# A change to a kernel

A Trainium2 kernel in raw Bass. Each change is traced through the code before it is run; then its result is given, and at the end why.

## The inputs

From the reference program:

~~~python
D_MODEL = 1024
BATCH = 1
SEQ = 512
DEPTH = 1
DEC_BATCH = 8
DEC_SEQ = 4
PAST_LEN = 1024
PAGE_SIZE = 128
GLA_HEADS = 4
GLA_DK = 64
GLA_DV = 128
GLA_GATE_RANK = 16
GLA_TAU = 16.0
GLA_CHUNK = 16
GLA_WIDTH = GLA_HEADS * GLA_DV
NSA_HEADS = 8
NSA_KV_GROUPS = 2
NSA_REP = NSA_HEADS // NSA_KV_GROUPS
NSA_DH = 64
NSA_WIDTH = NSA_HEADS * NSA_DH
KV_WIDTH = NSA_KV_GROUPS * NSA_DH
CMP_STRIDE = 16
CMP_LEN = 2 * CMP_STRIDE
SEL_BLOCK = 64
SEL_PER = SEL_BLOCK // CMP_STRIDE
SEL_TOP_N = 16
WINDOW = 512
Q_BLOCK = 64
D_FF = 2816
CONV_W = 3
RMS_EPS = 1e-6
BIG = 1e30
IN_SIZES = (GLA_HEADS * GLA_DK, GLA_HEADS * GLA_DK, GLA_WIDTH, GLA_GATE_RANK, GLA_WIDTH,
            NSA_WIDTH, KV_WIDTH, KV_WIDTH, KV_WIDTH, KV_WIDTH, KV_WIDTH, KV_WIDTH, 3 * NSA_HEADS)
D_IN = sum(IN_SIZES)
kernel_name = "hymba_gla_nsa_convffn_step"
~~~

The reference program's inputs, by name, type and shape:

~~~text
x_prompt: float32 [1, 512, 1024]
x_sample: float32 [8, 4, 1024]
cache_kv: float32 [1, 80, 128, 4, 2, 64]
cache_win: float32 [1, 8, 512, 2, 2, 64]
state_gla: float32 [1, 8, 4, 64, 128]
state_conv: float32 [1, 8, 2, 2816]
page_table: int32 [8, 8]
c_prompt: float32 [1, 1024]
c_sample: float32 [8, 1024]
norm1: float32 [1, 1024]
norm2: float32 [1, 1024]
w_ada: float32 [1, 1024, 6144]
b_ada: float32 [1, 6144]
w_in: float32 [1, 1024, 2856]
w_gla_a: float32 [1, 16, 256]
b_gla_a: float32 [1, 256]
gla_norm: float32 [1, 512]
q_norm: float32 [1, 64]
kc_norm: float32 [1, 64]
ks_norm: float32 [1, 64]
kw_norm: float32 [1, 64]
w_ck: float32 [1, 32, 64, 64]
w_cv: float32 [1, 32, 64, 64]
nsa_norm: float32 [1, 512]
w_out: float32 [1, 1024, 1024]
w_up: float32 [1, 1024, 2816]
w_gate: float32 [1, 1024, 2816]
conv_w: float32 [1, 3, 2816]
conv_b: float32 [1, 2816]
w_down: float32 [1, 2816, 1024]
~~~

## The kernel

This version passes the check below. Parts that the changes do not touch are left out, as marked.

~~~python
from contextlib import ExitStack
import numpy as np
import concourse.bass as bass
from concourse import mybir
F32 = mybir.dt.float32
I32 = mybir.dt.int32
F32R = mybir.dt.float32r
ALU = mybir.AluOpType
ACT = mybir.ActivationFunctionType
AX = mybir.AxisListType
P = 128
D = 1024
KD = D // P
SEQ = 512
NB = 8
TS = 4
NS = NB * TS
# ... lines 18 to 20 left out
TOK = SEQ + NS
HALF = TOK // 2
QT = SEQ // P
TILES = QT + 1
ROWS = [P] * QT + [NS]
# ... lines 26 to 32 left out
G = 2
R = 4
# ... lines 35 to 41 left out
DF = 2816
FT = DF // P
EPS = 1e-6
# ... lines 45 to 51 stand in the diff
ZW = Z_NG + 3 * G * R
PTW = 1664
STREAM = ([("a", n) for n in range(4)]
          + [("w", 0, 512), ("w", C_GA, 528), ("w", C_GV, 512),
# ... lines 56 to 59 left out
def projection_units():
    units = []
    for n, item in enumerate(STREAM):
        if item[0] == "a":
            continue
        c0, width = item[1], item[2]
        if c0 == 0:
            units += [("f", n, ("gqk", j), P * j, P) for j in range(4)]
        elif c0 == C_GA:
            units += [("f", n, ("ga", 0), 0, 16)] + [("f", n, ("gr", j), 16 + P * j, P) for j in range(4)]
        else:
# ... lines 71 to 82 stand in the diff
        cols[name] = (at, at + width)
        at += width
    return cols, at
CC, CW = constant_columns()
def constants():
    c = np.zeros((P, CW), np.float32)
    def put(name, a):
        a = np.asarray(a, np.float32)
        c[:a.shape[0], CC[name][0]:CC[name][0] + a.shape[1]] = a
    slope = 2.0 ** -np.arange(1, G * R + 1)
    p = np.arange(P)[:, None]
    put("ident", np.eye(P))
    gap = (SEQ - P + p) - np.arange(SEQ)[None]
    put("dist", np.where(gap >= 0, gap, 1000 * BIG))
    t = P * np.arange(QT)[None, :, None] + p[:, :, None]
    e = CST * np.arange(32)[None, None] + CMP - 1
    ok = (t >= e) & (np.arange(32) < NCP)
    put("cbias", np.where(ok[:, :, None], slope[None, None, :, None] * (t - e)[:, :, None], BIG).reshape(P, -1))
# ... lines 101 to 103 left out
    put("tri16", tri / TAU)
    b, s = np.arange(NS) // TS, np.arange(NS) % TS
    stri = (b[:, None] == b[None]) & (s[:, None] <= s[None])
    put("stri", stri)
    put("stri16", stri / TAU)
    put("pair", np.arange(P)[:, None] // 64 == np.arange(P)[None] // 64)
    row, turn_seq = np.arange(PR) % NS, np.arange(PR) // NS
    rs, rt = slope[row // TS][:, None], (row % TS)[:, None]
    put("sbias", rs * (PAST + rt - np.arange(PAST)[None]))
    col = np.arange(NS)
    its = SPT * np.arange(TURNS)[None, :, None] + turn_seq[:, None, None]
    seen = (col[None, None] // TS == its) & (col % TS <= rt[:, :, None])
    put("nbias", np.where(seen, rs[:, :, None] * (rt[:, :, None] - col % TS), BIG).reshape(PR, -1))
    d = WIN + rt - np.arange(WIN)[None]
    put("wbias", np.where(d <= WIN, rs * d, BIG))
    put("dcbias", rs * (PAST + rt - (CST * np.arange(NCS)[None] + CMP - 1)))
    g = np.arange(PR) // (R * TS)
    put("group", (g[:, None] == g[None]) & (row[:, None] % TS == row[None] % TS))
# ... lines 122 to 128 stand in the diff
    def __init__(self, eng, sem):
        self.eng, self.sem, self.base, self.n, self.i, self.per = eng, sem, 0, 0, None, 0
    def mark(self, ins):
        ins.then_inc(self.sem, 1)
        self.n += 1
    def settle(self):
        at = self.base + self.n
        self.eng.wait_ge(self.sem, at if self.i is None else self.i * self.per + at)
# ... lines 137 to 144 left out
def hybrid_layer(nc, A, out, cst):
    scr_gate = nc.dram_tensor("scr_gate", (SPT, G * R, TS, 3, TURNS), F32, kind="Internal").ap()
    with ExitStack() as ctx:
        def sb(name, shape, dt=F32):
            return ctx.enter_context(nc.sbuf_tensor(name, shape, dt))
        def sem(name):
            return ctx.enter_context(nc.semaphore(name))
        ctx.enter_context(nc.allow_non_contiguous_dma(reason="small gathers of gates and scalars"))
        twin = [ctx.enter_context(nc.psum_tensor(f"bank{n}", [P, 2, 512], F32)) for n in ("01", "23", "47", "56")]
        bank = [twin[n][:, h, :] for n, h in ((0, 0), (0, 1), (1, 0), (1, 1), (2, 0), (3, 0), (3, 1), (2, 1))]
# ... lines 155 to 165 left out
        with ExitStack() as scope:
            feat, ring, z, gr, qk, room, cs = [scope.enter_context(nc.sbuf_tensor(n, sh, F32)) for n, sh in shapes.items()]
# ... lines 168 to 185 left out
        def at(a, *shape, rows=P):
            n = 1
            for s in shape:
                n *= s
            v = room[0:rows, a:a + n]
            if len(shape) == 2:
                return v.rearrange("p (a b) -> p a b", b=shape[1])
            if len(shape) == 3:
                return v.rearrange("p (a b c) -> p a b c", b=shape[1], c=shape[2])
            return v
        def const(name, rows=P):
            return cs[0:rows, CC[name][0]:CC[name][1]]
# ... lines 198 to 204 left out
        ident, eps = const("ident"), const("eps")
        zf = z[:, :, :].rearrange("p a b -> p (a b)")
        rf = ring[:, :, :].rearrange("p a b -> p (a b)")
        cond, cexp = at(0, P, rows=SEQS * KD), at(1024, P, rows=SEQS * KD)
        frows = qk[0:20, :, :].rearrange("p a b -> p (a b)")[:, 0:DF]
        rows = at(9984, P, rows=74)
# ... lines 211 to 216 stand in the diff
        gqk = at(3328, 4, TOK)
        gaT = at(5504, TOK, rows=16)
        la, lt = at(6048, TILES, 256), at(7328, TILES, 256)
# ... lines 220 to 227 left out
        S = at(0, 2, DV)
# ... lines 229 to 244 left out
        ones = at(18432, P)
# ... lines 246 to 288 left out
        def down_tile(s, k):
            c = k // KD
            low, high = down_part(s, c)
            w = slice((k - PARTS[c][0]) * P, (k - PARTS[c][0] + 1) * P)
            return low[:, w], high[:, w]
        ld_cond, ld_rows, ld_const, ld_consts, ld_x, ld_frows, ld_small = map(
            sem, ("ld_cond", "ld_rows", "ld_const", "ld_consts", "ld_x", "ld_frows", "ld_small"))
        ld_place = [sem(f"ld_place{n}") for n in range(4)]
        cols_t, cols_ok, cexp_ok, csil_ok, cT_t, cT_ok, conv_t, conv_ok = map(
# ... lines 298 to 305 stand in the diff
        la_out, la_ok, lal_ok, lag_ok, b_out, dl_ok, ex_ok, glaq_ok = map(
            sem, ("la_out", "la_ok", "lal_ok", "lag_ok", "b_out", "dl_ok", "ex_ok", "glaq_ok"))
        dec_ok, keyc_ok, att_out, att_ok, o_out, o_ok = map(
            sem, ("dec_ok", "keyc_ok", "att_out", "att_ok", "o_out", "o_ok"))
        ld_s0, vm_ok, sg_out, sg_ok = map(sem, ("ld_s0", "vm_ok", "sg_out", "sg_ok"))
        gla_over, ld_wk, ld_wv = map(sem, ("gla_over", "ld_wk", "ld_wv"))
        st, st_y = sem("st"), sem("st_y")
        st_gla, st_gate = sem("st_gla"), sem("st_gate")
        cmp_pe, cmp_dve, cmp_act = map(sem, ("cmp_pe", "cmp_dve", "cmp_act"))
        cs_out, cs_ok, ce_ok, cp_ok, cpt_out, cpt_ok = map(
# ... lines 316 to 328 stand in the diff
        ld_d = [[sem(f"ld_d{k}{c}") for c in range(3)] for k in range(2)]
        w_high_ok, w_split, u_high_ok, u_split, d_high_ok, d_split = map(
            sem, ("w_high_ok", "w_split", "u_high_ok", "u_split", "d_high_ok", "d_split"))
        fh_ok, fl_ok, ah_ok, al_ok = map(sem, ("fh_ok", "fl_ok", "ah_ok", "al_ok"))
        y_ok, res_ok, a_ok = [[sem(f"{n}_ok{k}") for k in range(2)] for n in ("y", "res", "a")]
        y_out, yt_out = map(sem, ("y_out", "yt_out"))
        u_out, cv_ok, cvd_ok, gel_ok = map(sem, ("u_out", "cv_ok", "cvd_ok", "gel_ok"))
        ut_t, ut_ok = sem("ut_t"), sem("ut_ok")
        dve_steps, act_steps = sem("dve_steps"), sem("act_steps")
        ATT = [(r, br, t, g) for r in range(R) for br in range(2) for t in range(QT) for g in range(G)]
# ... lines 339 to 341 left out
            return (td_ok, sum(on_dve)) if on_dve[u] else (ta_ok, u + 1 - sum(on_dve))
        def pt_home(u):
            r, br, t, g = ATT[u]
# ... lines 345 to 356 stand in the diff
            return (fe_ok, 4 * turn + k // 2 + 1) if k % 2 else (feat_ok, 6 * turn + k // 2 + 1)
        def ada_bank(m):
            return bank[(4 if m < 4 else 2) + m % 2]
        def ada_rows(m):
            return arow[(0 if m < 4 else 2) + m % 2]
        def stream_slot(n):
            p = PLACE[n]
            return ring[:, p, :] if p < 2 else zf[:, (p - 2) * SLOT:(p - 1) * SLOT]
# ... lines 365 to 368 left out
        def unit_home(unit):
            kind, _, (name, j), _, width = unit
            if kind == "t":
                return z[0:ROWS[j], j, name:name + width]
# ... lines 373 to 394 left out
        def _(sp):
# ... lines 396 to 398 left out
            sp.dma_start(cond[KD:SEQS * KD, :], A["c_sample"].rearrange("s (k p) -> (s k) p", p=P)).then_inc(ld_cond, 16)
            sp.dma_start(cs[:, 0:FIRST], cst[:, 0:FIRST]).then_inc(ld_const, 16)
# ... lines 401 to 411 left out
            for n, item in enumerate(STREAM):
                former = [m for m in range(n) if PLACE[m] == PLACE[n]]
                if former:
                    sp.wait_ge(*DONE[former[-1]])
                c0, width = (item[1] * 512, 512) if item[0] == "a" else item[1:]
                sp.dma_start(stream_slot(n)[:, 0:KD * width].rearrange("p (k n) -> p k n", k=KD),
                             (w_ada if item[0] == "a" else w_in)[:, :, c0:c0 + width]).then_inc(loaded(n)[0], 16)
# ... lines 419 to 421 left out
                if n == 5:
# ... lines 423 to 432 left out
                    sp.dma_start(cs[:, FIRST:CW], cst[:, FIRST:CW]).then_inc(ld_consts, 16)
            sp.wait_ge(*DONE[-2])
# ... lines 435 to 466 left out
            sp.wait_ge(*DONE[-1])
            sp.wait_ge(st_gla, 32)
            for b in range(NB):
                load_keys(b)
                if b == 4:
                    sp.wait_ge(st, 16 * 12)
                    sp.wait_ge(mx_ok, KD)
                    sp.wait_ge(mgs_ok, 1)
# ... lines 475 to 531 left out
        def _(pool):
# ... lines 533 to 535 left out
            pool.wait_ge(feat_ok, 6)
# ... lines 537 to 540 left out
            for b in range(NB // 2):
                pool.tensor_scalar(vm[0][:, b, :], z[0:NS, QT, 0:H * DV], const("seqmask", NS)[:, b:b + 1], None,
                                   ALU.mult).then_inc(vm_ok, 1)
            pool.wait_ge(sg_out, 2)
            for b in range(NB // 2):
                pool.tensor_scalar(vm[1][:, b, :], z[0:NS, QT, 0:H * DV],
                                   const("seqmask", NS)[:, NB // 2 + b:NB // 2 + b + 1], None,
                                   ALU.mult).then_inc(vm_ok, 1)
            pool.wait_ge(o_ok, 2 * QT)
            pool.dma_start(out[6].rearrange("l b (p hh) d e -> (l b hh d) p e", p=2), S).then_inc(st_gla, 16)
            pool.wait_ge(gla_over, 1)
# ... lines 552 to 558 stand in the diff
                                       ALU.mult).then_inc(hb_ok, 1)
            pool.wait_ge(gate_ok, 1)
            for b in range(NB):
# ... lines 562 to 597 left out
        def _(pe):
# ... lines 599 to 604 left out
            flip(bank[1][:, 0:KD * SEQS], cexp, KD * SEQS).then_inc(cT_t, 1)
            def norm_columns(turn, first, last):
                for k in range(first, last):
                    if k == 5 or k == 6:
                        pe.wait_ge(mod_ok, k - 2)
# ... lines 610 to 620 left out
            def ada_group(m):
                n = STREAM.index(("a", m))
                pe.wait_ge(*loaded(n))
                w = stream_slot(n)[:, 0:KD * 512].rearrange("p (k n) -> p k n", k=KD)
                if m == 4:
                    pe.wait_ge(unit_act, EARLY // 2)
                    pe.wait_ge(unit_dve, EARLY // 2)
                if m >= 2:
                    pe.wait_ge(mod_ok, m - 1)
                for k in range(KD):
                    band = slice((k % 4) * BAND, (k % 4 + 1) * BAND)
                    last = pe.matmul(ada_bank(m)[band, :], cT[:, k, :], w[:, k, :],
                                     start=(k < 4), stop=(k >= 4), skip_group_check=True)
                last.then_inc(ada_out, 1)
            def ada_flip(m):
# ... lines 636 to 642 stand in the diff
                pe.wait_ge(*loaded(n))
                item = STREAM[n]
                w = stream_slot(n)[:, 0:KD * item[2]].rearrange("p (k n) -> p k n", k=KD)
# ... lines 646 to 652 stand in the diff
                                         w[:, k, 0:width], start=(k == 0), stop=(k == KD - 1))
                else:
                    for k in range(KD):
# ... lines 656 to 670 stand in the diff
            ada_flip(0)
            norm_transposes(0)
            for m in (2, 3):
# ... lines 674 to 679 left out
            for u in range(EARLY):
                unit_product(u)
                if u == 2:
                    pe.wait_ge(ld_frows, 48)
# ... lines 684 to 689 stand in the diff
            pe.wait_ge(ld_small, 80)
            pe.wait_ge(samp_ok, 2)
            pe.wait_ge(ld_consts, 16)
            for t in range(TILES):
                dst = bank[4 + t // 2][0:ROWS[t], (t % 2) * 256:(t % 2 + 1) * 256]
                pe.matmul(dst, gaT[:, t * P:t * P + ROWS[t]], wga[:, :], start=True, stop=False)
                last = pe.matmul(dst, const("tri", 1)[:, 0:ROWS[t]], bga[:, :], start=False, stop=True)
# ... lines 697 to 702 stand in the diff
                for t in range(QT):
                    pe.matmul(bank[4 + p][:, t * P:(t + 1) * P], la[:, t, p * P:(p + 1) * P], const("tri16"),
                              start=True, stop=True)
                last = pe.matmul(bank[6][:, p * NS:(p + 1) * NS], la[0:NS, QT, p * P:(p + 1) * P],
                                 const("stri16", NS), start=True, stop=True)
            last.then_inc(b_out, 1)
# ... lines 709 to 714 stand in the diff
                t, p, u = step // 2, step % 2, step % 2
                pe.wait_ge(keyc_ok, step + 1)
                for hh in range(2):
                    part = slice(hh * DK, (hh + 1) * DK)
                    for c in range(NCH):
                        pe.matmul(bank[4 + hh][:, c * CH:(c + 1) * CH], keyc[u][part, c, :],
                                  qe[part, p, t * P + c * CH:t * P + (c + 1) * CH], start=True, stop=True)
# ... lines 722 to 729 stand in the diff
                pe.wait_ge(att_ok, step + 1)
                if step >= 1:
                    pe.wait_ge(o_ok, step)
                for hh in range(2):
                    part, head = slice(hh * DK, (hh + 1) * DK), 2 * p + hh
                    v = z[:, t, head * DV:(head + 1) * DV]
                    dst = bank[6 + hh][:, 0:P]
                    pe.matmul(dst, att[:, u, hh, :], v, start=True, stop=(t == 0))
                    if t:
                        pe.matmul(dst, qg[part, p, t * P:(t + 1) * P], S[part, p, :], start=False, stop=True)
                for hh in range(2):
                    part, head = slice(hh * DK, (hh + 1) * DK), 2 * p + hh
# ... lines 742 to 744 left out
            for h in range(H):
                p, part = h // 2, slice((h % 2) * DK, (h % 2 + 1) * DK)
# ... lines 747 to 755 left out
            for h in range(H):
# ... lines 757 to 759 left out
                for b in range(NB):
                    last = pe.matmul(bank[4 + h % 2][:, p * NS + b * TS:p * NS + (b + 1) * TS], s0[part, b, p, :],
                                     qg[part, p, SEQ + b * TS:SEQ + (b + 1) * TS],
                                     start=False, stop=(b == NB - 1), skip_group_check=True)
# ... lines 764 to 770 left out
            for half in range(2):
                pe.wait_ge(vm_ok, NB // 2 * (half + 1))
                if half:
                    pe.wait_ge(sg_ok, 4)
                for h in range(H):
                    p, part = h // 2, slice((h % 2) * DK, (h % 2 + 1) * DK)
# ... lines 777 to 782 stand in the diff
            ada_flip(11)
            pe.wait_ge(gla_over, 1)
            pe.wait_ge(unit_act, 15)
            pe.wait_ge(unit_dve, 14)
# ... lines 787 to 795 left out
            for j, c in enumerate((Z_KC, Z_VC, Z_KS, Z_KW)):
# ... lines 797 to 805 left out
            pe.wait_ge(mod_ok, 12)
# ... lines 807 to 813 left out
            def fold(dst, raw):
# ... lines 815 to 823 left out
            for n, (kv, b) in enumerate(((1, 6), (0, 4))):
                pe.wait_ge(cmp_dve, n + 1)
                fold(lambda part: bank[b][part, 0:NCP], lambda g, h: praw[:, kv, g, h:h + NCP]).then_inc(cmp_pe, 1)
# ... lines 827 to 829 left out
            pe.matmul(bank[6][:, 0:NCP], const("pair"), ksq[:, 0:NCP], start=True, stop=True).then_inc(cmp_pe, 1)
# ... lines 831 to 870 left out
            def block_values(r):
                if r >= 2:
                    pe.wait_ge(osq_ok, r - 1)
# ... lines 874 to 876 left out
            def values(r, br):
# ... lines 878 to 881 left out
                for k in range(QT):
                    for g in range(G):
                        last = pe.matmul(bank[6 + r % 2][g * DH:(g + 1) * DH, k * P:SEQ],
                                         z[:, k, v0 + g * DH:v0 + (g + 1) * DH],
                                         pt[br][g][:, k * 384 + k * P:k * 384 + SEQ],
                                         start=False, stop=(br == 1 and k == QT - 1), skip_group_check=True)
                last.then_inc(pv_out, 1)
            scores(0)
            scores(1)
            for n in range(NU // 2):
# ... lines 892 to 894 left out
                if n % 8 == 0:
                    block_values(n // 8)
# ... lines 897 to 903 stand in the diff
            for r in range(R):
                last = pe.matmul(bank[4][:, :], ones, osq[r], start=(r == 0), stop=(r == R - 1))
            last.then_inc(ss_out, 1)
            pe.wait_ge(ov_ok, R)
            pe.wait_ge(s_ok, NU)
            for k, n in enumerate((2, 3, 5, 6)):
                for t in range(QT):
                    last = flip(bank[n][:, t * P:(t + 1) * P], z[:, t, k * P:(k + 1) * P])
                last.then_inc(mg_t, 1)
# ... lines 913 to 919 stand in the diff
                if w == 0:
                    pe.wait_ge(ld_k[slot][0], 64 * (q // 2 + 1))
                elif w == 3:
# ... lines 923 to 925 left out
                elif p >= PIECES + 2:
# ... lines 927 to 931 left out
            def band(s):
                return slice(s * NS, (s + 1) * NS)
            def sample_turn(u, following):
# ... lines 935 to 944 left out
                else:
                    pe.wait_ge(mx_ok, H)
                    pe.wait_ge(orr_ok, 1)
                    pe.wait_ge(mgs_ok, 1)
# ... lines 949 to 978 left out
                pe.matmul(bank[4][0:PR, 128:128 + NCS], const("group", PR), pc, start=True, stop=True).then_inc(da_pe, 1)
# ... lines 980 to 1023 left out
            pe.wait_ge(mxq_ok, 1)
# ... lines 1025 to 1098 left out
        def _(act_eng):
# ... lines 1100 to 1112 left out
            def norm(turn):
                first = 3 * KD * turn
                a.wait_ge(feat_ok, 6 * turn + 1)
                for k in range(1, KD, 2):
                    a.wait_ge(xn_t, 9 * turn + k + 1 + (k > 4))
                    a.activation(feat[:, k, 0:SEQ], norm_bank(k)[:, :], ACT.Identity, bias=mod[:, first + k, 0:1],
# ... lines 1119 to 1121 left out
            norm_roots(0)
            norm(0)
            def unit_out_of_bank(n):
# ... lines 1125 to 1132 stand in the diff
                steps.link(a.activation(v, la[0:rows_, tiles, :], ACT.Abs))
# ... lines 1134 to 1139 stand in the diff
                                   (ebl, bT[:, :, P - 1:SEQ:P], 1.0), (efac, efac, 1.0),
                                   (ebs, tail[:, :, TS - 1::TS], 1.0)):
                last = a.activation(dst, src, ACT.Exp, scale=sign)
            last.then_inc(ex_ok, 1)
            a.wait_ge(glaq_ok, 1)
            def decays(step):
                t, p, u = step // 2, step % 2, step % 2
                if step >= 2:
                    a.wait_ge(keyc_ok, step - 1)
# ... lines 1149 to 1155 left out
            unit_out_of_bank(EARLY + 2)
            for step in range(2 * QT):
                if step + 2 < 2 * QT:
# ... lines 1159 to 1164 stand in the diff
            a.wait_ge(unit_dve, 14)
            for t in range(TILES):
                m = ROWS[t]
# ... lines 1168 to 1170 left out
                for j, c in enumerate((Z_KS, Z_KW)):
# ... lines 1172 to 1177 left out
            for r in range(R):
                a.wait_ge(q_t, r + 1)
                a.activation(qT[:, r, 0:SEQ], bank[4 + r][:, :], ACT.Copy, scale=qgain[:, 0:1]).then_inc(qT_ok, 1)
# ... lines 1181 to 1207 left out
            def transposed(n):
                for u in (2 * n, 2 * n + 1):
# ... lines 1210 to 1213 left out
                    if u >= 16 and (u % 8) < 4:
                        a.wait_ge(pv_out, u // 8 - 1)
                    a.activation(pt_home(u), bank[4 + u % 2][:, 0:(t + 1) * P].rearrange("p (k c) -> p k c", c=P),
                                 ACT.Copy).then_inc(ta_ok, 1)
            def out_squares(r):
                a.wait_ge(ov_ok, r + 1)
                a.activation(osq[r], bank[6 + r % 2][:, :], ACT.Square).then_inc(osq_ok, 1)
# ... lines 1221 to 1228 left out
            a.wait_ge(ss_out, 1)
            root(orr, bank[4][:, :], 1.0 / (G * R * DH)).then_inc(orr_ok, 1)
            def rounded_features(turn, first, last):
                for k in range(first, min(last, KD)):
                    a.wait_ge(*(normed(1, k) if turn else (mx_ok, k + 1)))
                    a.activation(rounded(qk[:, k, 0:SEQ]), feat[:, k, 0:SEQ], ACT.Copy).then_inc(fh_ok, 1)
                if last > KD:
                    a.wait_ge(*((feat_ok, 12) if turn else (mx_ok, KD + 2)))
                    a.activation(rounded(qk[:, :, SEQ:TOK]), feat[:, :, SEQ:TOK], ACT.Copy).then_inc(fh_ok, 1)
            def piece(p):
                a.wait_ge(dt_out, p + 1)
                a.activation(piece_home(p), bank[piece_bank(p)][:, :], ACT.Copy).then_inc(dt_act, 1)
            def sample_turn(u, following):
# ... lines 1242 to 1255 left out
                a.activation(dpt[:, 0:8, :].rearrange("p (a k) n -> p a (k n)", a=2), wide[:, :, :], ACT.Copy).then_inc(da_act, 1)
                pieces(22, PIECES)
            a.wait_ge(pv_out, 2 * R)
# ... lines 1259 to 1269 left out
            for n in range(KD):
                a.wait_ge(ld_w[n % 2], 48 * (n // 2 + 1))
                behind(a, y_out, n - 1)
                a.activation(rounded(w_high[n % 2]), w_raw[n % 2], ACT.Copy).then_inc(w_high_ok, 1)
            def rounded_up(n):
                for j in range(2):
                    a.wait_ge(ld_u[n % 2][j], 16 * (n // 2 + 1))
                    a.activation(rounded(u_high[n % 2][j]), u_low[n % 2][j], ACT.Copy).then_inc(u_high_ok, 1)
# ... lines 1278 to 1299 left out
            def rounded_act(n):
                a.wait_ge(a_ok[n % 2], n // 2 + 1)
                a.activation(rounded(act_high(n)), act[:, n, :], ACT.Copy).then_inc(ah_ok, 1)
            def rounded_down(n):
                for c in range(3):
                    low, high = down_part(n % 2, c)
                    a.wait_ge(ld_d[n % 2][c], 16 * (n // 2 + 1))
                    a.activation(rounded(high), low, ACT.Copy).then_inc(d_high_ok, 1)
# ... lines 1308 to 1318 left out
        def _(v):
# ... lines 1320 to 1334 left out
            v.tensor_copy(cT[:, :, 0:SEQS],
                          bank[1][:, 0:KD * SEQS].rearrange("p (s k) -> p k s", k=KD)).then_inc(cT_ok, 1)
# ... lines 1337 to 1341 left out
            def norm(turn):
                first = 3 * KD * turn
                v.wait_ge(mod_ok, 4 if turn == 0 else 12)
# ... lines 1345 to 1347 left out
                for k in range(0, KD, 2):
                    v.wait_ge(xn_t, 9 * turn + k + 1 + (k > 4))
                    v.tensor_scalar(feat[:, k, 0:SEQ], norm_bank(k)[:, :], gain[:, k, 0:1], mod[:, first + k, 0:1],
                                    ALU.mult, ALU.add).then_inc(feat_ok, 1)
                v.wait_ge(xn_t, 9 * turn + 6)
                src = bank[6][:, 0:KD * NS].rearrange("p (k b t) -> p k b t", k=KD, t=TS)
                dst = per_seq(feat[:, :, SEQ:TOK])
                v.tensor_tensor(dst, src, spread(gain[:, :, 1:SEQS], TS), ALU.mult).then_inc(feat_ok, 1)
                v.wait_ge(feat_ok, 6 * turn + 5)
                v.tensor_tensor(dst, dst, spread(mod[:, first:first + KD, 1:SEQS], TS), ALU.add).then_inc(feat_ok, 1)
            def ada_row_out(m):
                v.wait_ge(ada_out, m + 1)
                v.tensor_copy(ada_rows(m), ada_bank(m)[:, :]).then_inc(ada_row, 1)
            def mod_group(m):
                v.wait_ge(ada_t, m + 1)
                v.tensor_tensor(mod[:, 4 * m:4 * m + 4, :],
                                ada_bank(m)[:, 0:4 * SEQS].rearrange("p (e c) -> p e c", c=SEQS),
                                spread(cols[:, 16 + 4 * m:20 + 4 * m], SEQS), ALU.add).then_inc(mod_ok, 1)
            def unit_out_of_bank(n):
                home = unit_home(UNITS[n])
                v.wait_ge(unit_out, n + 1)
                v.tensor_copy(home, unit_bank(n)[0:home.shape[0], 0:home.shape[-1]]).then_inc(unit_dve, 1)
# ... lines 1370 to 1376 left out
            for n in range(1, EARLY, 2):
                unit_out_of_bank(n)
# ... lines 1379 to 1385 stand in the diff
                if n == 9:
                    v.wait_ge(samp_out, 2)
                    v.tensor_copy(gaT[:, SEQ:TOK], bank[6][0:16, 0:NS])
                    v.tensor_copy(gr[:, :, SEQ:TOK],
                                  bank[6][:, NS:5 * NS].rearrange("p (j n) -> p j n", j=4)).then_inc(samp_ok, 1)
# ... lines 1391 to 1396 left out
            for j, (m, tiles) in enumerate(((P, slice(0, QT)), (NS, slice(QT, TILES)))):
# ... lines 1398 to 1427 left out
            def chunk_keys(step):
                t, p, u = step // 2, step % 2, step % 2
                v.wait_ge(dec_ok, step + 1)
# ... lines 1431 to 1437 left out
            for step in range(2 * QT):
                t, p, u = step // 2, step % 2, step % 2
                v.wait_ge(att_out, step + 1)
# ... lines 1441 to 1445 left out
                v.wait_ge(o_out, step + 1)
# ... lines 1447 to 1492 left out
            for t in range(TILES):
                m = ROWS[t]
                src = z[0:m, t, Z_Q:Z_KC].rearrange("p (g r d) -> p g r d", g=G, r=R)
                dst = qn[0:m, t, :].rearrange("p (r g d) -> p g r d", g=G, r=R)
                rs = sq[0:m, t, 0:8].rearrange("p (g r) -> p g r", g=G)
                v.tensor_tensor(dst, src, spread(rs, DH), ALU.mult).then_inc(qn_ok, 1)
# ... lines 1499 to 1559 left out
            def block_weights(t):
# ... lines 1561 to 1575 left out
                steps.mark(v.tensor_tensor(s, s, among(const("cmask")[:, t * 32:(t + 1) * 32], G * R), ALU.mult))
# ... lines 1577 to 1585 left out
                              bank[4 + t % 2][:, 0:2 * P].rearrange("p (g n) -> p g n", g=2)).then_inc(cpt_ok, 1)
            def biased(n):
                for u in (2 * n, 2 * n + 1):
# ... lines 1589 to 1595 stand in the diff
                                           ALU.add, ALU.min, smn[:, u % 8:u % 8 + 1]).then_inc(s_ok, 1)
            def gated(n):
                r, br, t, _ = ATT[2 * n]
# ... lines 1599 to 1606 left out
            def transposed(n):
                for u in (2 * n, 2 * n + 1):
# ... lines 1609 to 1612 left out
                    if u >= 16:
                        v.wait_ge(pv_out, u // 8 - 1)
                    v.tensor_copy(pt_home(u), bank[4 + u % 2][:, 0:(t + 1) * P].rearrange("p (k c) -> p k c", c=P)).then_inc(td_ok, 1)
            def out_columns(r):
                v.wait_ge(pv_out, 2 * r + 2)
                v.tensor_scalar(feat[:, H + r, 0:SEQ], bank[6 + r % 2][:, :], cols[:, 70 + r:71 + r], None,
                                ALU.mult).then_inc(ov_ok, 1)
# ... lines 1620 to 1628 left out
            for k, n in enumerate((2, 3, 5, 6)):
                v.wait_ge(mg_t, k + 1)
                v.tensor_tensor(feat[:, k, 0:SEQ], bank[n][:, :], gr[:, k, 0:SEQ], ALU.mult).then_inc(mx_ok, 1)
            v.wait_ge(orr_ok, 1)
# ... lines 1633 to 1639 stand in the diff
            link(v.memset(qbd, 0.0))
            v.wait_ge(ld_g, 16)
            def queries(u):
                for g in range(G):
                    part = slice(g * DH, (g + 1) * DH)
# ... lines 1645 to 1651 left out
            def raw_output(u):
                for g in range(G):
                    part, first = slice(g * DH, (g + 1) * DH), SEQ + u * SPT * TS
                    src = bank[u][part, 0:P].rearrange("p (s g r t) -> p s g r t", s=SPT, g=G, r=R)[:, :, g, :, :]
                    last = v.tensor_copy(feat[part, H:KD, first:first + SPT * TS].rearrange("p r (s t) -> p s r t", s=SPT), src)
                return last
            def sample_turn(u, following):
# ... lines 1659 to 1661 left out
                v.tensor_tensor(dwin[:, 0:WIN], bank[7][0:PR, :], const("wbias", PR), ALU.add).then_inc(da_dve, 1)
# ... lines 1663 to 1712 left out
                mine = gdec[:, :, u:u + 1]
# ... lines 1714 to 1741 left out
            v.tensor_tensor(sqs, feat[:, H:KD, SEQ:TOK], feat[:, H:KD, SEQ:TOK], ALU.mult).then_inc(mxq_ok, 1)
            link(v.tensor_tensor(feat[:, H:KD, SEQ:TOK], feat[:, H:KD, SEQ:TOK], spread(cols[:, 66 + H:66 + KD], NS), ALU.mult))
            v.wait_ge(mx_act, TILES + 3)
            v.tensor_tensor(feat[:, H:KD, SEQ:TOK], feat[:, H:KD, SEQ:TOK], among(ors, R), ALU.mult).then_inc(mx_ok, 2)
            def residual(first):
                gate = (2 + 3 * first) * KD
                for n in range(KD):
# ... lines 1749 to 1753 left out
                    v.tensor_tensor(per_seq(yT[:, s, SEQ:TOK]), per_seq(span[s][:, SEQ:TOK]),
                                    spread(m[:, 1:SEQS], TS), ALU.mult).then_inc(y_ok[s], 1)
# ... lines 1756 to 1821 left out
~~~

## The check

Each version is built for the chip and then run in the instruction-level simulator with its race detector on. The run must end, and the outputs must be finite and agree with the reference within bounds. A version can fail by a data race, a semaphore race, a deadlock, NaN or inf, wrong values, a read of memory that it has not written, or a refusal by the build. The simulator fills memory that was never written with NaN and refuses most reads of bytes that still belong to an earlier tile.

## Change 1, to the kernel above

~~~diff
--- before.py
+++ after.py
@@ -45,7 +45,7 @@
 BIG = 1e30
 SEQS = 1 + NB
 BAND = 32
-FIRST = P + 1 + SEQS
+FIRST = P + 1 + BAND
 TAU = 16.0
 C_GQ, C_GV, C_GA, C_GR, C_NQ, C_KC, C_END = 0, 512, 1024, 1040, 1552, 2064, 2856
 Z_GV, Z_Q, Z_KC, Z_VC, Z_KS, Z_VS, Z_KW, Z_VW, Z_NG = 0, 512, 1024, 1152, 1280, 1408, 1536, 1664, 1792
@@ -71,12 +71,12 @@
             z = 0 if c0 == C_GV else Z_Q + c0 - C_NQ
             units += [("t", n, (z, t), 0, width) for t in range(TILES)]
     return units
-LATE = 144
+LATE = 176
 UNITS = projection_units()
 EARLY = 14
 def constant_columns():
     at, cols = 0, {}
-    for name, width in (("ident", P), ("eps", 1), ("fold", SEQS), ("dist", SEQ), ("cbias", QT * G * R * 32), ("cmask", QT * 32),
+    for name, width in (("ident", P), ("eps", 1), ("fold", BAND), ("dist", SEQ), ("cbias", QT * G * R * 32), ("cmask", QT * 32),
                         ("tri", P), ("tri16", P), ("stri", NS), ("stri16", NS), ("pair", P),
                         ("sbias", PAST), ("nbias", TURNS * NS), ("wbias", WIN), ("dcbias", NCS + 1),
                         ("group", PR), ("seqmask", NB), ("block", NSEL), ("slope", G * R)):
@@ -122,7 +122,7 @@
     put("seqmask", b[:, None] == np.arange(NB)[None])
     put("block", np.tile(np.arange(NSEL), (P, 1)))
     put("slope", np.tile(slope, (P, 1)))
-    put("fold", p % 32 == np.arange(SEQS)[None])
+    put("fold", p % BAND == np.arange(BAND)[None])
     put("eps", np.full((P, 1), EPS))
     return c
 class Steps:
@@ -211,6 +211,7 @@
         xn, junk = at(4864, TILES, D), at(10112, D)
         kgain = at(13856, 2, DH)
         silu = at(3584, H, TOK)
+        srow = [at(14000 + 512 * n, 512) for n in range(2)]
         arow = [at(n, 512) for n in (1408, 256, 1408, 18608)]
         qn = at(14000, TILES, G * R * DH)
         sqj = at(2560, 768)
@@ -298,8 +299,8 @@
             sem, ("cols_t", "cols_ok", "cexp_ok", "csil_ok", "cT_t", "cT_ok", "conv_t", "conv_ok"))
         ada_out, ada_row, ada_t, mod_ok = map(sem, ("ada_out", "ada_row", "ada_t", "mod_ok"))
         rstd_ok, xn_ok, xn_t, feat_ok, fe_ok, ld_x0 = map(sem, ("rstd_ok", "xn_ok", "xn_t", "feat_ok", "fe_ok", "ld_x0"))
-        unit_out, unit_act, unit_dve, samp_out, samp_ok = map(
-            sem, ("unit_out", "unit_act", "unit_dve", "samp_out", "samp_ok"))
+        unit_out, unit_act, unit_dve, samp_out, samp_ok, sr_out, sr_ok = map(
+            sem, ("unit_out", "unit_act", "unit_dve", "samp_out", "samp_ok", "sr_out", "sr_ok"))
         qsq_ok, qss_ok, qrs_ok, qn_ok, q_t, qT_ok, k_t, kT_ok, kv_ok = map(
             sem, ("qsq_ok", "qss_ok", "qrs_ok", "qn_ok", "q_t", "qT_ok", "k_t", "kT_ok", "kv_ok"))
         gexp_ok, gate_ok = map(sem, ("gexp_ok", "gate_ok"))
@@ -316,13 +317,13 @@
             sem, ("cs_out", "cs_ok", "ce_ok", "cp_ok", "cpt_out", "cpt_ok"))
         hb_free, hb_ok, s_out, s_ok, e_ok, f_ok, t_out, ta_ok, td_ok = map(
             sem, ("hb_free", "hb_ok", "s_out", "s_ok", "e_ok", "f_ok", "t_out", "ta_ok", "td_ok"))
-        pv_out, op_out, osq_ok, ov_ok, ss_out, orr_ok, mg_t, ones_ok = map(
-            sem, ("pv_out", "op_out", "osq_ok", "ov_ok", "ss_out", "orr_ok", "mg_t", "ones_ok"))
+        pv_out, op_out, osq_ok, ov_ok, ss_out, orr_ok, mg_t = map(
+            sem, ("pv_out", "op_out", "osq_ok", "ov_ok", "ss_out", "orr_ok", "mg_t"))
         ld_k = [[sem(f"ld_k{n}{h}") for h in range(2)] for n in range(2)]
         ld_v, v_free, dt_out, dt_act, dt_dve, dq_ok = map(sem, ("ld_v", "v_free", "dt_out", "dt_act", "dt_dve", "dq_ok"))
         da_pe, da_dve, da_act = map(sem, ("da_pe", "da_dve", "da_act"))
         ld_g, mx_act, mx_t, mx_ok = map(sem, ("ld_g", "mx_act", "mx_t", "mx_ok"))
-        mgs_t, mgs_ok, mxq_ok = map(sem, ("mgs_t", "mgs_ok", "mxq_ok"))
+        mgs_ok, mxq_ok = map(sem, ("mgs_ok", "mxq_ok"))
         gs_ok, init_ok = sem("gs_ok"), sem("init_ok")
         ld_w = [sem(f"ld_w{k}") for k in range(2)]
         ld_u = [[sem(f"ld_u{k}{j}") for j in range(2)] for k in range(2)]
@@ -345,12 +346,14 @@
             first = pt[br][g][:, t * P:(t + 1) * P]
             return bass.AP(tensor=first.tensor, offset=first.offset, ap=[first.ap[0], [384, t + 1], [1, P]])
         DONE = []
-        done_a = done_u = done_s = 0
+        done_a = done_u = 0
         for n, item in enumerate(STREAM):
             mine = [u for u in UNITS if u[1] == n]
             done_a, done_u = done_a + (item[0] == "a"), done_u + len(mine)
-            done_s += bool(mine) and mine[0][0] == "f"
-            DONE.append((ada_out, done_a) if not mine else (samp_out, done_s) if mine[0][0] == "f" else (unit_out, done_u))
+            DONE.append((ada_out, done_a) if not mine else (sr_out, 1) if item[1] == 0
+                        else (unit_out, done_u - (mine[0][0] == "t")))
+        ROWED = [n for n, item in enumerate(STREAM) if item[0] == "w"]
+        ROW_BANK = [4, 5, 4, 3, 3, 3]
         def norm_bank(k):
             return bank[(0, 1, 2, 3, 7, 4, 5, 0)[k]]
         def normed(turn, k):
@@ -552,7 +555,7 @@
             pool.dma_start(out[7].rearrange("l b (p hh) d e -> (l hh d) b p e", p=2), s0).then_inc(st_gla, 16)
             pool.wait_ge(hb_free, 1)
             pool.wait_ge(st_gla, 32)
-            pool.memset(ones, 1.0).then_inc(ones_ok, 1)
+            pool.memset(ones, 1.0).then_inc(hb_ok, 1)
             for r in range(R):
                 for g in range(G):
                     pool.tensor_scalar(hb[:, 2 * r + g, :], const("dist"), const("slope")[:, g * R + r:g * R + r + 1], None,
@@ -636,7 +639,7 @@
                 pe.wait_ge(ada_row, m + 1)
                 for e in range(4):
                     last = pe.matmul(ada_bank(m)[:, e * SEQS:(e + 1) * SEQS], ada_rows(m)[:, e * P:(e + 1) * P],
-                                     const("fold"), start=True, stop=True)
+                                     const("fold")[:, 0:SEQS], start=True, stop=True)
                 last.then_inc(ada_t, 1)
             def unit_product(u):
                 kind, n, dst, c0, width = UNITS[u]
@@ -646,7 +649,11 @@
                 if u >= 4:
                     pe.wait_ge(unit_act if u % 2 == 0 else unit_dve, (u - 4) // 2 + 1 if u < EARLY else u // 2)
                 b = unit_bank(u)
-                if kind == "t":
+                if kind == "t" and dst[1] == QT:
+                    r = ROWED.index(n)
+                    pe.wait_ge(sr_ok, r + 1)
+                    last = pe.matmul(b[0:NS, 0:width], const("fold"), srow[r % 2][:, 0:width], start=True, stop=True)
+                elif kind == "t":
                     t = dst[1]
                     for k in range(KD):
                         last = pe.matmul(b[0:ROWS[t], 0:width], feat[:, k, t * P:t * P + ROWS[t]],
@@ -656,15 +663,25 @@
                         last = pe.matmul(b[0:width, :], w[:, k, c0:c0 + width], feat[:, k, 0:SEQ],
                                          start=(k == 0), stop=(k == KD - 1))
                 last.then_inc(unit_out, 1)
-                if kind == "f" and UNITS[u + 1][1] != n:
-                    pe.wait_ge(conv_ok, 1)
-                    pe.wait_ge(feat_ok, 6)
-                    for j, (_, _, _, c0, width) in enumerate([m for m in UNITS if m[1] == n]):
-                        for k in range(KD):
-                            last = pe.matmul((bank[7] if item[1] == 0 else bank[6])[0:width, j * NS:(j + 1) * NS],
-                                             w[:, k, c0:c0 + width], feat[:, k, SEQ:TOK],
-                                             start=(k == 0), stop=(k == KD - 1))
-                    last.then_inc(samp_out, 1)
+            def sample_rows(r):
+                n = ROWED[r]
+                item = STREAM[n]
+                w = stream_slot(n)[:, 0:KD * item[2]].rearrange("p (k n) -> p k n", k=KD)
+                c0 = 16 if item[1] == C_GA else 0
+                if c0:
+                    for k in range(KD):
+                        pe.matmul(bank[6][0:16, 0:NS], w[:, k, 0:16], feat[:, k, SEQ:TOK], start=(k == 0), stop=(k == KD - 1))
+                for k in range(KD):
+                    band = slice((k % 4) * BAND, (k % 4 + 1) * BAND)
+                    last = pe.matmul(bank[ROW_BANK[r]][band, 0:item[2] - c0], feat[:, k, SEQ:TOK], w[:, k, c0:item[2]],
+                                     start=(k < 4), stop=(k >= 4), skip_group_check=True)
+                last.then_inc(sr_out, 1)
+            def sample_columns(r):
+                pe.wait_ge(sr_ok, r + 1)
+                for j in range(4):
+                    dst = bank[7][:, j * NS:(j + 1) * NS] if r == 0 else bank[6][:, (j + 1) * NS:(j + 2) * NS]
+                    last = pe.matmul(dst, srow[r % 2][:, j * P:(j + 1) * P], const("fold"), start=True, stop=True)
+                last.then_inc(samp_out, 1)
             pe.wait_ge(cT_ok, 1)
             ada_group(0)
             ada_group(1)
@@ -684,6 +701,19 @@
                     for f in range(FT):
                         last = flip(bank[7][:, f * 20:(f + 1) * 20], frows[:, f * P:(f + 1) * P], 20)
                     last.then_inc(conv_t, 1)
+                if u == 3:
+                    pe.wait_ge(feat_ok, 6)
+                    pe.wait_ge(mod_ok, 4)
+                    sample_rows(0)
+                if u == 4:
+                    pe.wait_ge(conv_ok, 1)
+                    sample_columns(0)
+                if u == 6:
+                    sample_rows(1)
+                if u == 8:
+                    sample_columns(1)
+                if u == 10:
+                    sample_rows(2)
             pe.wait_ge(unit_act, EARLY // 2)
             pe.wait_ge(unit_dve, EARLY // 2)
             pe.wait_ge(mod_ok, 4)
@@ -697,6 +727,7 @@
             last.then_inc(la_out, 1)
             unit_product(EARLY)
             unit_product(EARLY + 1)
+            sample_rows(3)
             ada_group(4)
             pe.wait_ge(lag_ok, 2)
             for p in range(2):
@@ -709,6 +740,7 @@
             unit_product(EARLY + 2)
             unit_product(EARLY + 3)
             ada_flip(4)
+            pe.wait_ge(sr_ok, 4)
             ada_group(5)
             pe.wait_ge(glaq_ok, 1)
             for step in range(2 * QT):
@@ -722,8 +754,13 @@
                 flip(bank[4][:, 2 * P:3 * P], keyc[u][:, NCH - 1, :]).then_inc(att_out, 1)
                 if step in (1, 3):
                     ada_flip(5 + step // 2)
+                    if step == 3:
+                        pe.wait_ge(sr_ok, 5)
                     ada_group(6 + step // 2)
                 unit_product(EARLY + 4 + step)
+                if step in (2, 7):
+                    pe.wait_ge(mod_ok, 6 if step == 2 else 8)
+                    sample_rows(4 if step == 2 else 5)
                 if step == 5:
                     ada_flip(7)
                     ada_group(8)
@@ -777,6 +814,7 @@
                     last = pe.matmul(bank[4 + 2 * half + p][part, :], kdsT[:, p, part],
                                      vm[half][:, :, h * DV:(h + 1) * DV], start=True, stop=True)
                 last.then_inc(sg_out, 1)
+            pe.wait_ge(sr_ok, 6)
             for m in range(9, 12):
                 ada_flip(m - 1)
                 ada_group(m)
@@ -897,7 +935,7 @@
                 if n % 4 == 1 and n >= 4:
                     values((n // 4 - 1) // 2, (n // 4 - 1) % 2)
             values(R - 1, 1)
-            pe.wait_ge(ones_ok, 1)
+            pe.wait_ge(hb_ok, 1)
             pe.wait_ge(osq_ok, R)
             pe.wait_ge(ta_ok, NU - NU // 4)
             pe.wait_ge(td_ok, NU // 4)
@@ -913,7 +951,7 @@
             pe.wait_ge(mx_ok, 2)
             for k in range(H):
                 last = flip(bank[7][:, k * NS:(k + 1) * NS], z[0:NS, QT, k * P:(k + 1) * P], NS)
-            last.then_inc(mgs_t, 1)
+            last.then_inc(mg_t, 1)
             def piece(p):
                 q, w, b = p // 7, p % 7, piece_bank(p)
                 slot, h = q % 2, w // 3
@@ -1125,8 +1163,14 @@
                 home = unit_home(UNITS[n])
                 a.wait_ge(unit_out, n + 1)
                 a.activation(home, unit_bank(n)[0:home.shape[0], 0:home.shape[-1]], ACT.Copy).then_inc(unit_act, 1)
+            def sample_rows_out(r):
+                n = STREAM[ROWED[r]][2] - (16 if r == 1 else 0)
+                a.wait_ge(sr_out, r + 1)
+                a.activation(srow[r % 2][:, 0:n], bank[ROW_BANK[r]][:, 0:n], ACT.Copy).then_inc(sr_ok, 1)
             for n in range(0, EARLY, 2):
                 unit_out_of_bank(n)
+                if n in (2, 6, 10):
+                    sample_rows_out(n // 4)
             a.wait_ge(la_ok, 2)
             for rows_, tiles in ((P, slice(0, QT)), (NS, slice(QT, TILES))):
                 v = lt[0:rows_, tiles, :]
@@ -1134,6 +1178,7 @@
                 steps.link(a.activation(v, v, ACT.Exp, scale=-1.0))
                 a.activation(v, v, ACT.Ln, bias=1.0).then_inc(lal_ok, 1)
             unit_out_of_bank(EARLY)
+            sample_rows_out(3)
             a.wait_ge(dl_ok, 1)
             tail = bT[:, :, SEQ:TOK]
             for dst, src, sign in ((qe, qe, 1.0), (qg, bT, 1.0), (kes, tail, -1.0), (kds, kds, 1.0),
@@ -1159,6 +1204,9 @@
                     decays(step + 2)
                 if step % 2 == 0:
                     unit_out_of_bank(EARLY + 4 + step)
+                if step == 2:
+                    sample_rows_out(4)
+            sample_rows_out(5)
             unit_out_of_bank(EARLY + 12)
             unit_out_of_bank(EARLY + 14)
             a.wait_ge(unit_act, 15)
@@ -1379,7 +1427,7 @@
                 if n == 1:
                     v.wait_ge(conv_t, 1)
                     v.tensor_copy(conv[:, :, :], bank[7][:, 0:FT * 20].rearrange("p (f c) -> p f c", c=20)).then_inc(conv_ok, 1)
-                if n == 3:
+                if n == 5:
                     v.wait_ge(samp_out, 1)
                     v.tensor_copy(gqk[:, :, SEQ:TOK],
                                   bank[7][:, 0:4 * NS].rearrange("p (j n) -> p j n", j=4)).then_inc(samp_ok, 1)
@@ -1589,7 +1637,7 @@
                     r, br, t, g = ATT[u]
                     w = (t + 1) * P
                     v.wait_ge(s_out, u + 1)
-                    v.wait_ge(hb_ok, 2 * r + g + 1)
+                    v.wait_ge(hb_ok, 2 * r + g + 2)
                     if u >= 8:
                         v.wait_ge(t_out, u - 7)
                     v.tensor_tensor_reduce(sc[u % 8][:, 0:w], bank[u % 4][:, 0:w], hb[:, 2 * r + g, SEQ - w:SEQ], 1.0, 3e38,
@@ -1633,7 +1681,7 @@
             v.wait_ge(ov_ok, R)
             for r in range(R):
                 v.tensor_tensor(feat[:, H + r, 0:SEQ], feat[:, H + r, 0:SEQ], orr, ALU.mult).then_inc(mx_ok, 1)
-            v.wait_ge(mgs_t, 1)
+            v.wait_ge(mg_t, 5)
             v.tensor_tensor(feat[:, 0:H, SEQ:TOK], bank[7][:, 0:H * NS].rearrange("p (k n) -> p k n", k=H),
                             gr[:, :, SEQ:TOK], ALU.mult).then_inc(mgs_ok, 1)
             v.wait_ge(st, 16 * 12)
~~~

### Trace

1. Hunks in order.
- `FIRST` goes from 138 to 161 columns, `fold` from 9 to 32 columns, `LATE` from 144 to 176. The `fold` values become `p % BAND == arange(BAND)`.
- `srow[0..1]` is added at room 14000..15024.
- Semaphores `sr_out` and `sr_ok` are added; `ones_ok` and `mgs_t` are removed.
- `DONE` is redefined; `ROWED` and `ROW_BANK = [4,5,4,3,3,3]` are added.
- `ones` now increments `hb_ok`.
- `ada_flip` slices `fold`.
- The `QT` unit becomes a fold of `srow`; `sample_rows` and `sample_columns` replace the old sample block.
- PE gains calls and waits, ACT gains `sample_rows_out`, and DVE moves its first sample copy to n == 5.
- `hb_ok` thresholds rise by 1, and `mg_t` 5 replaces `mgs_t` 1.

2. Unit numbering. The first w item has 4 f units (0..3) and `C_GA` has 5 (4..8). Four token items have 5 each: 9..13, 14..18, 19..23 and 24..28. The total of 29 matches `unit_act` 15 plus `unit_dve` 14. The `QT` units are 13, 18, 23 and 28, for r = 2, 3, 4, 5. `ROWED` has six entries, as does `ROW_BANK`.

3. Arithmetic of `sample_rows`. For r = 0 the stationary operand `feat[:, k, SEQ:TOK]` is 128 by 32, and the moving operand `w[:, k, 0:512]` is 512 wide. The output is one 32-partition band. k = 0..3 start bands 0..3 and k = 4..7 add to them. Could one band's start clear another's sum? The Trainium skill's PSUM page says `first_mm` clears bank × quadrant only, and each band is one quadrant, so no. For r = 1, `c0 = 16` and the width is 528 - 16 = 512, which is one bank. All 128 rows of `srow` are then written.

4. Arithmetic of the folds. A `QT` unit has lhsT `fold` [128,32] and rhs `srow` [128,width], so its output is [32,width] and sums p % 32. `sample_columns` has lhsT `srow[:, jP:(j+1)P]` and rhs `fold`, so its output is 128 by 32 and feature-major. For r = 1 it lands in bank 6 columns (j+1)·32, where DVE reads `NS:5*NS`. The `ga` result sits at columns 0:32. Its group is already complete when later starts clear bits, and data is not cleared. `ada_flip` takes the first 9 fold columns, the same matrix as before.

5. Early PE loop against ACT and DVE. After u = 3, PE waits `feat_ok` 6 and `mod_ok` 4. DVE's `norm(0)` itself begins with `mod_ok` 4 and precedes its unit copies, so both are reachable. Rows 0 go to bank 4 and `sr_out` becomes 1. ACT after unit 2 waits `sr_out` 1; PE needs only unit 0 copied to run u = 4. After u = 4, PE waits `conv_ok` 1 (DVE after unit 1, from `conv_t` at u = 2) and `sr_ok` 1. `samp_out` becomes 1 before unit 5, and DVE reads it after unit 5. Rows 1 follow u = 6, ACT drains them after unit 6, and `sample_columns(1)` follows u = 8. DVE reads at n = 9, where `samp_out` is 2. Rows 2 follow u = 10, ACT drains after unit 10, and u = 13 waits `sr_ok` 3. There is no cycle.

6. Who last held banks 4 and 5? `norm_bank` gives bank 4 to k = 5 and bank 5 to k = 6. The DVE read of k = 6 is inside `feat_ok` 6. The ACT read of k = 5 increments `fe_ok` in a left-out line; unit 0 contracts over every k of `feat`, and its feature waits are left out too. Since unit 0 consumes k = 5's result, its ordering must cover that read. Ada banks 4/5 are released by `mod_ok` 4. Bank 4 is reused for r = 2 after `sr_ok` 1, and `la_out` uses banks 4, 5, 6 after `sr_ok` 3 and both sample copies (`samp_ok` 2).

7. Bank 3. Before r = 3, PE has waited for all 14 early copies. Later units wait `u//2`, a depth of two. `unit_bank` is left out, so their banks cannot be quoted. Ada m = 5 uses bank 3 after `sr_ok` 4. Rows 4 at step 2 wait `mod_ok` 6, so group 5's bank has been read. Ada 7 at step 3 waits `sr_ok` 5. Rows 5 at step 7 wait `mod_ok` 8, and ada 9 comes after `sr_ok` 6. Every reuse is closed by a printed wait.

8. Can the two `mod_ok` waits deadlock? `ada_flip(5)` is at PE step 1, while the wait for 6 moves from step 3 (inside `ada_group(7)`) to step 2. If DVE's `mod_group(5)` came after its `o_out` 3 wait, PE would stop before producing that. The DVE placement is left out; a flip at step 1 suggests a copy within step 1. Likewise `ada_flip(7)` at step 5 precedes the wait for 8 at step 7 by two steps. This stays open but has no evidence against it.

9. ACT late. After unit 14 it drains rows 3; PE issued these after unit 15, which needs only the early copies. At step 2 it drains rows 4 after unit 20, and PE issues them after unit 20. Rows 5 are drained after the loop; PE issues them after unit 25, before unit 28 needs `sr_ok` 6. ACT's own waits at steps 3..7 do not need rows 5.

10. `srow` reuse. The write for r = 2 follows `sr_out` 3, after `sample_columns(0)`. r = 3 follows `sample_columns(1)`, r = 4 follows unit 13 and r = 5 follows unit 18, all earlier in PE order. The Trainium skill's TensorE page states that matmuls complete in program order, so `sr_out` covers those readers.

11. Weight slots. `DONE` for item 0 is `sr_out` 1, which is after units 0..3 too. `C_GA` waits `unit_out` 9, after rows 1. `C_GV` waits 13, meaning unit 12 is finished, with rows 2 earlier; unit 13 no longer reads `w`. Then come 18, 23 and 28 with rows 3, 4 and 5 after units 15, 20 and 25. No slot is refilled early. Each `sample_rows` follows a unit of its own item that waited on `loaded`.

12. `srow` memory. It ends at 15024. `kgain` ends at 13984, `junk` at 11136, and `ones` and `arow[3]` start above 18000. `qn` shares 14000, but its inputs follow ACT's `unit_act` 15 and `unit_dve` 14 waits, and unit 28 is the last `srow` reader. The homes of `qe`, `keyc`, `att`, `vm` and `s0` are left out, so an overlap with one of them cannot be excluded.

13. Merged semaphores. Pool increments `hb_ok` for `ones` first, then eight times for `hb`. PE wants at least 1, and DVE wants 2r+g+2, from 2 to 9. All increments come from one engine's compute stream. `mg_t` reaches 4, then 5, on PE alone, and DVE waits 1..4 then 5. The semaphore total is unchanged.

14. Constants. 161 is within `LATE` 176, as 138 was within 144. The first load covers all of `fold`. `LATE`'s use is left out; the growth is about 100 bytes.

15. Weighing. No printed line gives a fault. The riskiest new access is ACT's write of `srow` at 14000 during the GLA phase. Its own reuse is closed by `a.wait_ge(sr_out, r + 1)`, while hidden neighbours stay unproved. Next is the earlier `mod_ok` 6 wait. The forecast is a pass, with a race over room space or a deadlock as the residual risks.

Verdict before the run: it passes the check (chance of passing: 77 in 100).

### Result

The version passed the check. It also gave the right result on a Trainium2 chip.

## Why change 1 passed

A near version failed with a data race:

~~~text
RaceCondition: Single-core race (core 0)
WRITE(ring) without proper synchronization with prior op READ(ring) which is PE instruction #197, but this WRITE is only synchronized with PE instructions through #196. The current op is SDMA packets on HWDGE queue of SP (qSPDynamicHW) engines 0,1,2,3,4,5,6,7,8,9,10,11,12,13,14,15 (#29 on engine 0).
Prior Instruction I-2750 :  PE Matmult wait:S[unit_dve]>=2 out=[dt.float32@bank23_set+512:[[1024, 128], [1, 512]]] in=[dt.float32@feat_set:[[4352, 128], [1, 512]], dt.float32@ring_set+4496:[[8448, 128], [1, 128]]] start_tensor_calc=True stop_tensor_calc=False tile_size=(128, 128) tile_position=(0, 0) 
[cut]
~~~

From that version to this one:

~~~diff
--- before.py
+++ after.py
@@ -347,10 +347,10 @@
             return bass.AP(tensor=first.tensor, offset=first.offset, ap=[first.ap[0], [384, t + 1], [1, P]])
         DONE = []
-        done_a = done_u = done_s = 0
+        done_a = done_u = 0
         for n, item in enumerate(STREAM):
             mine = [u for u in UNITS if u[1] == n]
             done_a, done_u = done_a + (item[0] == "a"), done_u + len(mine)
-            done_s += bool(mine) and mine[0][0] == "f"
-            DONE.append((ada_out, done_a) if not mine else (sr_out, done_s) if mine[0][0] == "f" else (unit_out, done_u - 1))
+            DONE.append((ada_out, done_a) if not mine else (sr_out, 1) if item[1] == 0
+                        else (unit_out, done_u - (mine[0][0] == "t")))
         ROWED = [n for n, item in enumerate(STREAM) if item[0] == "w"]
         ROW_BANK = [4, 5, 4, 3, 3, 3]
~~~

The tightest place is when SP may refill a weight slot. The item at `C_GA` owns units 4..8, while `sample_rows(1)` runs at `if u == 6`, before units 7 and 8 read the same weights.

The near version gave every feature item `(sr_out, done_s)`, so this one released at `sr_out` 2, after `sample_rows(1)`. Its message names PE #197, with SP synchronized only through #196. #197 waits `unit_dve` >= 2 and reads `ring_set+4496`. Unit 7 is odd and waits (7-4)//2+1 = 2. With the slot base at 8·528 = 4224, the offset is 272 = 16+2·128, its first weight tile. #196 is likely the last matmul of `sample_rows(1)`.

Here only `item[1] == 0` uses `(sr_out, 1)`, right because its rows follow unit 3, its last. `C_GA` uses `(unit_out, 9)`: unit 8 finished, and the rows lie earlier in PE order. Token items release at `done_u - 1`; their last unit reads `srow`, not the slot, and their rows come earlier.

The rule, from the code and the message: the release must count the last PE reader of the slot. That matmuls complete in order is the TensorE page's statement.

The trace in hindsight. The forecast was right. Step 11 decided it: `C_GA` waits `unit_out` 9, the value the near version lacked, though the step did not say why `sr_out` 2 would be too early. Step 7's "closed by a printed wait" goes beyond the print, since `unit_bank` is left out; the message's `bank23_set+512` shows unit 7 writing bank 3. Steps 6, 8 and 12 rested on left-out feature waits, DVE placement and room homes. The pass settles step 8's deadlock doubt for this build and shows no race reported on step 12's `srow` space. The correct chip result is one separate observation of the values.

To carry over. When work on a streamed weight slot is moved among its other readers, find the slot's last reader in PE order for each item and check that the refill's semaphore value is reached only after it.
